# A change to a kernel

A Trainium2 kernel in raw Bass. Each change is traced through the code before it is run; then its result is given, and at the end why.

## The inputs

From the reference program:

~~~python
D_MODEL = 1024
BATCH = 1
SEQ = 256
DEPTH = 2
CHUNK = 64
N_PREV_CHUNKS = 8
BAND = CHUNK * (N_PREV_CHUNKS + 1)
MAX_REL = 128
HEAD_DIM = 64
MIX_WIDTH = D_MODEL
D_SB = MIX_WIDTH // 2
D_CA = MIX_WIDTH - D_SB
H_SB = D_SB // HEAD_DIM
H_CA = D_CA // HEAD_DIM
SB_QBLOCK = 128
D_FF = int(round(8 * D_MODEL / 3 / 256)) * 256
FFN_RESIDUAL = 0.5
ALPHA = (2 * DEPTH) ** 0.25
BETA_INIT = (8 * DEPTH) ** -0.25
LN_EPS = 1e-5
RMS_EPS = 1e-6
kernel_name = "hybrid_stickbreak_chunkattn_macaron_deepnorm"
_drawn_inputs = setup_inputs
def setup_inputs(seed: int = 0) -> dict:
    key = jax.random.key(seed)
    ks = jax.random.split(key, 32)
    f32 = jnp.float32
    L, D, F = DEPTH, D_MODEL, D_FF
    std_d = D ** -0.5
    std_f = F ** -0.5
    def nrm(k, shape, std):
        return jax.random.normal(k, shape, f32) * std
    def gain(k, shape):
        return 1.0 + 0.02 * jax.random.normal(k, shape, f32)
    x = jax.random.normal(ks[0], (BATCH, SEQ, D), f32)
    w_in = jnp.concatenate([
        nrm(ks[1], (L, D, D_SB), std_d),
        nrm(ks[2], (L, D, D_SB), std_d),
        nrm(ks[3], (L, D, D_SB), std_d * BETA_INIT),
        nrm(ks[4], (L, D, D_CA), std_d),
        nrm(ks[5], (L, D, D_CA), std_d),
        nrm(ks[6], (L, D, D_CA), std_d * BETA_INIT),
    ], axis=-1)
    return {
        "x": x,
        "ffn1_w_gate": nrm(ks[7], (L, D, F), std_d),
        "ffn1_w_up": nrm(ks[8], (L, D, F), std_d),
        "ffn1_w_down": nrm(ks[9], (L, F, D), std_f * BETA_INIT),
        "ln1_g": gain(ks[10], (L, D)),
        "ln1_b": 0.02 * jax.random.normal(ks[11], (L, D), f32),
        "w_in": w_in,
        "rel_bias": 0.1 * jax.random.normal(ks[12], (L, H_CA, 2 * MAX_REL + 1), f32),
        "sb_out_g": gain(ks[13], (L, D_SB)),
        "ca_out_g": gain(ks[14], (L, D_CA)),
        "w_out": nrm(ks[15], (L, MIX_WIDTH, D), MIX_WIDTH ** -0.5 * BETA_INIT),
        "ln2_g": gain(ks[16], (L, D)),
        "ln2_b": 0.02 * jax.random.normal(ks[17], (L, D), f32),
        "ffn2_w_gate": nrm(ks[18], (L, D, F), std_d),
        "ffn2_w_up": nrm(ks[19], (L, D, F), std_d),
        "ffn2_w_down": nrm(ks[20], (L, F, D), std_f * BETA_INIT),
        "ln3_g": gain(ks[21], (L, D)),
        "ln3_b": 0.02 * jax.random.normal(ks[22], (L, D), f32),
    }
def setup_inputs(seed=0):
    import zlib
    import numpy as np
    out = dict(_drawn_inputs(seed))
    spreads = {}
    factors = {}
    for name, (base, spread) in spreads.items():
        noise = np.random.default_rng([zlib.crc32(name.encode()), seed]).standard_normal(out[name].shape)
        drawn = base * np.exp(spread * noise) if base else spread * noise
        out[name] = __import__('jax').numpy.asarray(drawn.astype(out[name].dtype))
    for name, factor in factors.items():
        out[name] = (out[name] * factor).astype(out[name].dtype)
    return out
~~~

## The kernel

This version passes the check below. Parts that the changes do not touch are left out, as marked.

~~~python
from contextlib import ExitStack
import numpy as np
import concourse.bass as bass
from concourse import mybir
ALU = mybir.AluOpType
ACT = mybir.ActivationFunctionType
F32 = mybir.dt.float32
F32R = mybir.dt.float32r
I32 = mybir.dt.int32
AX_X = mybir.AxisListType.X
P = 128
D = 1024
T = 256
DEPTH = 2
F = 2816
HD = 64
HEADS = 8
MAX_REL = 128
BAND = 2 * MAX_REL + P
KC = D // P
FP = F // (2 * P)
UW = 2048
LN_EPS = 1e-5
RMS_EPS = 1e-6
# ... lines 25 to 27 left out
RSQRT_SEED = float(0x5F3759DF)
FFN_UNITS = 3 * FP
WIN_UNITS = 12
WOUT_UNITS = 4
UNITS = 2 * FFN_UNITS + WIN_UNITS + WOUT_UNITS
ATT0 = FFN_UNITS
# ... lines 34 to 40 stand in the diff
        before.append(seen[s])
        seen[s] += 1
    return order, before, seen
LN_VARIANCE, LN_STEPS = 5, 10
SLOT, FILLED, PER_LAYER = unit_slots()
W_IN = [(kind, part, half) for kind, part in (("q", 0), ("k", 0), ("q", 1), ("k", 1), ("v", 0), ("v", 1))
# ... lines 47 to 53 stand in the diff
        def sb(name, shape, dt=F32):
            return ctx.enter_context(nc.sbuf_tensor(name, shape, dt))
        def sem(name):
            return ctx.enter_context(nc.semaphore(name))
        raw = sb("raw", [P, 3, UW])
        w_hi = sb("w_hi", [P, 3, UW], F32R)
        w_lo = sb("w_lo", [P, 3, UW], F32R)
        xT_hi = sb("xT_hi", [P, KC, T], F32R)
        xT_lo = sb("xT_lo", [P, KC, T], F32R)
        xn = sb("xn", [P, 2, D])
        xa = sb("xa", [P, 2, D])
        sg = sb("sg", [P, 512])
        hf = sb("hf", [P, 512])
        h_hi = sb("h_hi", [P, 2, T], F32R)
        h_lo = sb("h_lo", [P, 2, T], F32R)
# ... lines 69 to 85 stand in the diff
        mx = sb("mx", [P, 16])
# ... lines 87 to 96 stand in the diff
        lo_ready = sem("lo_ready")
        unit_used = sem("unit_used")
        x_loaded = sem("x_loaded")
        consts = sem("consts")
        kzero = sem("kzero")
# ... lines 102 to 104 left out
        xa_done = sem("xa_done")
# ... lines 106 to 115 left out
        att_par = sem("att_par")
# ... lines 117 to 121 left out
        unit_evac = sem("unit_evac")
# ... lines 123 to 125 left out
        lz_done = sem("lz_done")
        sp_done = sem("sp_done")
        spm_done = sem("spm_done")
# ... lines 129 to 135 stand in the diff
        nm_done = sem("nm_done")
# ... lines 137 to 147 stand in the diff
        def used(l, rel):
# ... lines 149 to 154 stand in the diff
            return l * 3 + p
        block = ctx.enter_context(nc.Block())
        @block.sync
        def _(sp):
            def load(slot, n, back=3):
                sp.wait_ge(lo_ready, n + (4 - back))
                sp.dma_start(raw[:, slot, :], stream[n]).then_inc(raw_ready[slot], 16)
            sp.dma_start(xn[:, :, :], x_in.rearrange("(b p) d -> p b d", p=P)).then_inc(x_loaded, 16)
            sp.sem_inc(lo_ready, 3)
            with sp.Fori(0, DEPTH) as l:
                with sp.Fori(0, (FFN_UNITS + WIN_UNITS) // 3) as i:
                    for s in range(3):
# ... lines 167 to 174 stand in the diff
            sp.dma_start(raw[:, 0, :], stream[DEPTH * UNITS - 1]).then_inc(raw_ready[0], 16)
            for tb in range(2):
                sp.wait_ge(xn_done, 4 * 3 * DEPTH - 2 * (1 - tb))
                sp.dma_start(out[tb * P:(tb + 1) * P, :], xn[:, tb, :]).then_inc(stored, 16)
            sp.wait_ge(stored, 32)
        @block.gpsimd
        def _(pool):
            nc.gpsimd.memset(ident, 0.0).then_inc(consts, 1)
# ... lines 183 to 196 stand in the diff
            def wait_alone(semaphore, value):
                pool.wait_ge(semaphore, value)
                pool.sem_inc(pool_steps, 1)
            def scale_x(tb):
                nc.gpsimd.tensor_scalar(xa[:, tb, :], xn[:, tb, :], ALPHA, None, ALU.mult).then_inc(xa_done, 1)
            def after_ln(l, p):
                for tb in range(2):
# ... lines 204 to 226 stand in the diff
                load_lnp(l * 3 + 1)
                for b in range(7):
                    if b < 6:
                        wait_alone(sp_done, l * 6 + (b + 1))
                        causal(sp_t, b, spm_done)
                    if b > 0:
                        wait_alone(w_done, l * 6 + b)
                        causal(pr_t, b - 1, wm_done)
# ... lines 235 to 239 left out
        def _(act):
            act.sem_inc(unit_used, 3)
            def split_hi(l, rel, slot, filled):
                act.wait_ge(raw_ready[slot], l * (16 * PER_LAYER[slot]) + 16 * (filled + 1))
                act.wait_ge(unit_used, used(l, rel - 3))
# ... lines 245 to 251 stand in the diff
                    tb, half = divmod(g, 2)
                    act.wait_ge(xt_done, count * 4 + (g + 1))
                    nc.scalar.activation(xT_hi[:, 4 * half:4 * half + 4, tb * P:(tb + 1) * P],
                                         bank[g][:, :].rearrange("p (c t) -> p c t", c=4),
                                         ACT.Copy).then_inc(xhi_done, 1)
            def rstd(l, p, tb):
                n = phase(l, p) * 2 + tb
                act.wait_ge(ln_step, n * LN_STEPS + LN_VARIANCE)
                nc.scalar.activation(lt[:, tb, 0:1], mv[:, tb, 1:2], ACT.Ln, bias=eps[:, 0:1]).then_inc(lnv_done, 1)
                act.wait_ge(lnv_done, n + 1)
                nc.scalar.activation(lt[:, tb, 1:2], lt[:, tb, 0:1], ACT.Exp, scale=-0.5).then_inc(rstd_done, 1)
            def after_ln(l, p):
                for tb in range(2):
                    rstd(l, p, tb)
                    x_hi(phase(l, p + 1), (tb,))
            def ffn(l, f):
                base = FFN_BASE[f]
                first = FILLED[base:base + 3]
# ... lines 270 to 275 stand in the diff
                split_hi(l, base + 3, 0, first[0] + 1)
                def h_high(j, hi):
                    act.wait_ge(hf_done, it(l, f, j) + 1)
                    nc.scalar.activation(hi[:, :, :], hf[:, :].rearrange("p (c t) -> p c t", c=2),
                                         ACT.Copy).then_inc(hhi_done, 1)
                def step(j):
                    act.wait_ge(unit_used, used(l, base + 3 * j + 1))
# ... lines 283 to 293 left out
            def band_out(l, i):
                act.wait_ge(band_mm, l * 4 + (i + 1))
                nc.scalar.activation(band[:, 2 * i:2 * i + 2, :],
                                     bank[2 + i % 2][:, :].rearrange("p (h s) -> p h s", h=2),
                                     ACT.Copy).then_inc(band_turned, 1)
            def evacuate(l, a):
                kind, part, half = W_IN[a]
                two = bank[a % 2][:, :].rearrange("p (c t) -> p c t", c=2)
                act.wait_ge(unit_used, used(l, ATT0 + a))
                if kind == "q":
                    nc.scalar.activation(qT[:, 4 * part + 2 * half:4 * part + 2 * half + 2, :], two,
                                         ACT.Copy, scale=QSCALE).then_inc(unit_evac, 1)
                elif kind == "k":
                    h0 = 8 * part + 4 * half
                    nc.scalar.activation(kpad[0:64, h0:h0 + 4:2, :], two[0:64], ACT.Copy)
                    nc.scalar.activation(kpad[64:128, h0 + 1:h0 + 4:2, :], two[64:128],
                                         ACT.Copy).then_inc(unit_evac, 1)
                else:
                    c0 = 512 * part + 256 * half
                    nc.scalar.activation(v[:, :, c0:c0 + 256], two, ACT.Copy).then_inc(unit_evac, 1)
            def log_keep(l, b):
                e = ez[:, b % 2, :]
                act.wait_ge(z_done, l * 6 + (b + 1))
                if b >= 2:
                    act.wait_ge(sp_done, l * 6 + (b - 1))
                nc.scalar.activation(e, Z[b % 2][:, :], ACT.Abs).then_inc(az_done, 1)
                act.wait_ge(az_done, l * 6 + (b + 1))
                nc.scalar.activation(e, e, ACT.Exp, scale=-1.0).then_inc(ez_done, 1)
                act.wait_ge(ez_done, l * 6 + (b + 1))
# ... lines 323 to 352 stand in the diff
                split_hi_at(l, ATT0 + 2)
                for a in range(3):
                    evacuate(l, a)
                    split_hi_at(l, ATT0 + a + 3)
                evacuate(l, 3)
                log_keep(l, 0)
                split_hi_at(l, ATT0 + 6)
                for b in range(5):
# ... lines 361 to 363 left out
                    if b == 4:
                        softmax_exp(l, 0)
                    split_hi_at(l, ATT0 + 7 + b)
                softmax_exp(l, 1)
                evacuate(l, 9)
# ... lines 369 to 390 stand in the diff
                x_hi(phase(l, 1), (0,))
                band_out(l, 0)
                band_out(l, 1)
# ... lines 394 to 396 left out
                x_hi(phase(l, 1), (1,))
# ... lines 398 to 402 left out
        def _(dve):
            def split_lo(l, rel, slot):
                dve.wait_ge(hi_ready, l * UNITS + (rel + 1))
                nc.vector.tensor_tensor(w_lo[:, slot, :], raw[:, slot, :], w_hi[:, slot, :].bitcast(F32),
                                        ALU.subtract).then_inc(lo_ready, 1)
            def x_lo(count):
                for g in range(4):
                    tb, half = divmod(g, 2)
                    dve.wait_ge(xhi_done, count * 4 + (g + 1))
                    part = slice(4 * half, 4 * half + 4), slice(tb * P, (tb + 1) * P)
# ... lines 413 to 416 left out
            def layer_norm(l, p):
                scale = 1.0 if p == 1 else 0.5
                dve.wait_ge(lnp_ready, phase(l, p) * 16 + 16)
                for tb in range(2):
                    n = phase(l, p) * 2 + tb
                    k = [0]
                    def done(ins):
                        k[0] += 1
                        ins.then_inc(ln_step, 1)
# ... lines 426 to 428 left out
                    dve.wait_ge(xa_done, n + 1)
# ... lines 430 to 455 left out
                    for cols in halves:
                        nc.vector.scalar_tensor_tensor(out=xn[:, tb, cols], in0=xn[:, tb, cols],
                                                       scalar=lt[:, tb, 4:5], in1=lnp[:, 1, cols],
                                                       op0=ALU.mult, op1=ALU.add).then_inc(xn_done, 1)
            def ffn(l, f):
                base = FFN_BASE[f]
                def gated(step, rel, first=False):
                    if not first:
                        dve.wait_ge(hlo_done, step)
                    dve.wait_ge(silu_done, step + 1)
                    dve.wait_ge(unit_used, used(l, base + rel))
                    nc.vector.tensor_tensor(hf[:, :], sg[:, :], bank[1][:, :], ALU.mult).then_inc(hf_done, 1)
                def h_low(step, hi, lo):
                    dve.wait_ge(hhi_done, step + 1)
# ... lines 470 to 475 left out
                def step(j):
# ... lines 477 to 480 left out
                with dve.Fori(0, FP - 2) as j:
                    step(j)
                    split_lo(l, base + 3 * j + 6, 0)
                step(FP - 2)
                h_low(it(l, f, FP - 1), hl_hi, hl_lo)
                split_lo(l, base + FFN_UNITS, 0)
            def split_lo_at(l, rel):
# ... lines 488 to 566 stand in the diff
                    split_lo_at(l, ATT0 + rel)
                softplus(l, 0)
                split_lo_at(l, ATT0 + 6)
                dve.wait_ge(band_ready, l + 1)
                for b in range(5):
                    softplus(l, b + 1)
# ... lines 573 to 595 stand in the diff
            split_lo(0, 0, 0)
            x_lo(0)
            with dve.Fori(0, DEPTH) as l:
                ffn(l, 0)
                layer_norm(l, 0)
                x_lo(phase(l, 1))
# ... lines 602 to 608 left out
        def _(pe):
# ... lines 610 to 613 left out
            def columns(l, rel, slot, out_bank, halves=(0, 1)):
                pe.wait_ge(lo_ready, split(l, rel))
                for c in halves:
                    for kc in range(KC):
                        w = slice(kc * 256 + c * P, kc * 256 + (c + 1) * P)
                        last = three(out_bank[:, c * T:(c + 1) * T], (w_hi[:, slot, w], w_lo[:, slot, w]),
                                     (xT_hi[:, kc, :], xT_lo[:, kc, :]), kc == 0, kc == KC - 1)
                if halves[-1] == 1:
                    last.then_inc(unit_used, 1)
            def rows(l, rel, slot, out_bank, halves=(0, 1)):
                pe.wait_ge(lo_ready, split(l, rel))
                for tb in halves:
                    for kc in range(KC):
                        w = slice(kc * 256, (kc + 1) * 256)
                        t = slice(tb * P, (tb + 1) * P)
                        last = three(out_bank[:, tb * 256:(tb + 1) * 256], (xT_hi[:, kc, t], xT_lo[:, kc, t]),
                                     (w_hi[:, slot, w], w_lo[:, slot, w]), kc == 0, kc == KC - 1)
                if halves[-1] == 1:
                    last.then_inc(unit_used, 1)
            def down(slot, hi, lo, c0, tbs, start=False, stop=False, halves=(0, 1)):
                for tb in tbs:
                    for half in halves:
                        for c in range(2):
                            w = slice(c * D + half * 512, c * D + half * 512 + 512)
                            t = slice(tb * P, (tb + 1) * P)
                            last = three(Y[tb][half][:, :], (hi[:, c0 + c, t], lo[:, c0 + c, t]),
# ... lines 640 to 642 left out
            def turn_x(tb, count=None, band_turned_by=None):
                if band_turned_by is not None:
                    pe.wait_ge(band_turned, band_turned_by)
                for half in range(2):
                    if count is not None:
                        pe.wait_ge(xn_done, (count - 1) * 4 + (2 * tb + half + 1))
                    for q in range(4):
                        c = (4 * half + q) * P
                        last = nc.tensor.transpose(bank[2 * tb + half][:, q * P:(q + 1) * P],
                                                   xn[:, tb, c:c + P], ident)
                    last.then_inc(xt_done, 1)
            def turn_band(l):
                pe.wait_ge(att_par, (l + 1) * 32)
# ... lines 656 to 666 stand in the diff
                for kh in range(2):
                    pe.wait_ge(xlo_done, count * 4 + (3 + kh))
                    for c in range(2):
                        for kc in range(4 * kh, 4 * kh + 4):
                            w = slice(kc * 256 + c * P, kc * 256 + (c + 1) * P)
                            o = bank[0][:, c * T:(c + 1) * T]
                            plain(o, w_hi[:, 0, w], xT_hi[:, kc, :], start=kc == 0 and c == 0)
                            plain(o, w_hi[:, 0, w], xT_lo[:, kc, :])
                            last = plain(o, w_lo[:, 0, w], xT_hi[:, kc, :], stop=kc == KC - 1)
                last.then_inc(unit_used, 1)
            def plain(o, w, x, start=False, stop=False):
                return nc.tensor.matmul(o, w, x, start=start, stop=stop, skip_group_check=True)
            def last_used(n):
                pe.wait_ge(y_done, n * 4 + 4)
                pe.sem_inc(unit_used, 1)
            def ffn(l, f, count):
                base = FFN_BASE[f]
# ... lines 684 to 690 left out
                def step(j, start):
                    gate_up(j)
                    pe.wait_ge(hlo_done, it(l, f, j) + 1)
                    pe.wait_ge(lo_ready, split(l, base + 3 * j + 4))
                    down(1, h_hi, h_lo, 0, (0, 1), start=start).then_inc(unit_used, 1)
# ... lines 696 to 700 left out
                pe.wait_ge(lo_ready, split(l, base + FFN_UNITS - 2))
                for tb in range(2):
                    last = down(1, h_hi, h_lo, 0, (tb,))
                    if tb == 1:
                        last.then_inc(unit_used, 1)
                    if tb == 0:
                        pe.wait_ge(hlo_done, it(l, f, FP))
                        pe.wait_ge(lo_ready, split(l, base + FFN_UNITS - 1))
# ... lines 709 to 711 left out
            def sb_scores(l, b):
                kb, heads = SB_BANKS[b]
                if b == 0:
                    pe.wait_ge(unit_evac, l * WIN_UNITS + 4)
                if b >= 2:
                    pe.wait_ge(w_done, l * 6 + (b - 1))
                m = 512 // len(heads)
                for i, h in enumerate(heads):
                    last = plain(Z[b % 2][:, i * m:(i + 1) * m], kpad[:, h, kb * P:(kb + 1) * P],
                                 qT[:, h // 2, T - m:T], start=i == 0)
                last.then_inc(z_done, 1)
            def sb_sums(l, b):
# ... lines 724 to 748 stand in the diff
                    pe.wait_ge(unit_evac, l * WIN_UNITS + 8)
                else:
                    pe.wait_ge(sa_done, l * 6 + b)
                m = 512 // len(heads)
                for i, h in enumerate(heads):
                    last = plain(bank[6][:, i * m:(i + 1) * m], qT[:, 4 + h // 2, qb * P:(qb + 1) * P],
# ... lines 755 to 791 stand in the diff
                f = rows if W_IN[a][0] == "v" else columns
                f(l, ATT0 + a, SLOT[ATT0 + a], bank[a % 2], halves)
            def attention(l):
                first_columns(l, ATT0, phase(l, 1))
# ... lines 796 to 811 left out
                w_in(l, 9, (1,))
                sb_sums(l, 5)
# ... lines 814 to 839 stand in the diff
                    for half in range(2):
                        d = down(SLOT[rels[2]], xT_hi, xT_lo, 4, (tb,), halves=(half,))
                        if (tb, half) == (1, 1):
# ... lines 843 to 849 stand in the diff
            with pe.Fori(0, DEPTH) as l:
                ffn(l, 0, phase(l, 0))
                turn_x(0, phase(l, 1))
                turn_band(l)
                turn_x(1, phase(l, 1), (l + 1) * 4)
                attention(l)
                turn_x(0, phase(l, 2))
# ... lines 857 to 862 left out
_ARGS = ["x", "ffn1_w_gate", "ffn1_w_up", "ffn1_w_down", "ln1_g", "ln1_b", "w_in", "rel_bias", "sb_out_g",
# ... lines 864 to 869 left out
def weight_stream(ins):
    units = []
    for l in range(DEPTH):
        for f in ("ffn1", "ffn2"):
# ... lines 874 to 879 left out
            if f == "ffn1":
                w = column_units(ins["w_in"][l])
                units += [w[6 * part + 2 * "qkv".index(kind) + half] for kind, part, half in W_IN]
                units += list(row_units(ins["w_out"][l]))
    return np.stack(units)
def kernel(**inputs):
    import concourse.bacc as bacc
    from concourse.bass_utils import run_bass_kernel_spmd
    ins = {k: np.asarray(inputs[k]) for k in _ARGS}
# ... lines 889 to 895 stand in the diff
        "x": ins["x"].reshape(T, D),
        "stream": weight_stream(ins),
        "ln_gb": ln,
        "mix_g": mix,
        "rel_band": rel,
    }
    arrays = {k: np.ascontiguousarray(a) for k, a in arrays.items()}
# ... lines 903 to 908 left out
~~~

## The check

Each version is built for the chip and then run in the instruction-level simulator with its race detector on. The run must end, and the outputs must be finite and agree with the reference within bounds. A version can fail by a data race, a semaphore race, a deadlock, NaN or inf, wrong values, a read of memory that it has not written, or a refusal by the build. The simulator fills memory that was never written with NaN and refuses most reads of bytes that still belong to an earlier tile. The race detector takes semaphore waits and drains, with what follows from them, as order. Queue order serves between TensorE's matmuls and transposes, except in the row-tile case below; on another engine it does not order a compute instruction's write after an earlier compute instruction's read, whatever the distance. It also counts as data races, when nothing orders them, two engines on one PSUM bank and 32-partition quadrant, reads included; two matmuls from different row tiles of one tiling mode into one bank and quadrant; and two Pool instructions in which different Q7 cores both read or both write the same 16 partitions, the cores being counted from each operand's start partition. A wait on an engine's compute instruction covers its earlier compute instructions. Most reads of SBUF or PSUM bytes last written under another tensor's name are refused, padding included.

## Change 1, to the kernel above

~~~diff
--- before.py
+++ after.py
@@ -34,7 +34,7 @@
 FFN_BASE = (0, FFN_UNITS + WIN_UNITS + WOUT_UNITS)
 def unit_slots():
     order = [n % 3 for n in range(FFN_UNITS)]
-    order += [a % 3 for a in range(WIN_UNITS)] + [(2 + a) % 3 for a in range(WOUT_UNITS)]
+    order += [a % 3 for a in range(WIN_UNITS)] + [1, 0, 2, 1]
     order += [n % 3 for n in range(FFN_UNITS)]
     seen, before = [0, 0, 0], []
     for s in order:
@@ -47,7 +47,13 @@
         for half in range(2)]
 SB_BANKS = [(1, (0, 1, 2, 3)), (0, (0, 1)), (0, (2, 3)), (1, (4, 5, 6, 7)), (0, (4, 5)), (0, (6, 7))]
 SB_LATER = {1: 0, 2: 0, 4: 3, 5: 3}
-CA_BANKS = [(0, (0, 1, 2, 3)), (0, (4, 5, 6, 7)), (1, (0, 1)), (1, (2, 3)), (1, (4, 5)), (1, (6, 7))]
+CA_BANKS = [(0, (0, 1, 2, 3)), (1, (0, 1)), (1, (2, 3)), (0, (4, 5, 6, 7)), (1, (4, 5)), (1, (6, 7))]
+def sb_view(tile, b):
+    kb, heads = SB_BANKS[b]
+    return tile[:, heads[0]:heads[-1] + 1, T:T + P] if kb else tile[:, heads[0]:heads[-1] + 1, 0:T]
+def ca_view(tile, b):
+    qb, heads = CA_BANKS[b]
+    return tile[:, heads[0]:heads[-1] + 1, P:P + T] if qb else tile[:, heads[0]:heads[-1] + 1, 0:P]
 def trunk(nc, x_in, stream, ln_gb, mix_g, rel_band, out):
     ctx = ExitStack()
     with ctx:
@@ -69,17 +75,17 @@
         hl_hi = sb("hl_hi", [P, 2, T], F32R)
         hl_lo = sb("hl_lo", [P, 2, T], F32R)
         lnp = sb("lnp", [P, 2, D])
-        mixg = sb("mixg", [P, D])
+        mixg = sb("mixg", [P, KC])
         band = sb("band", [P, HEADS, T])
         qT = sb("qT", [P, 8, T])
         kpad = sb("kpad", [P, 16, T])
         v = sb("v", [P, 2, D])
         ez = sb("ez", [P, 2, 512])
-        sp_t = sb("sp_t", [P, 6, 512])
-        pr_t = sb("pr_t", [P, 6, 512])
-        table = sb("table", [P, 4, P])
-        ident, neg_tri, neg_one, flip = (table[:, i, :] for i in range(4))
-        eps = sb("eps", [P, 1])
+        sp_t = sb("sp_t", [P, HEADS, T + P])
+        pr_t = sb("pr_t", [P, HEADS, T + P])
+        table = sb("table", [P, 5, P])
+        ident, neg_tri, neg_one, flip, head_mean = (table[:, i, :] for i in range(5))
+        eps = sb("eps", [P, 2])
         stats = sb("stats", [P, 2, 2, 6])
         mv = sb("mv", [P, 2, 2])
         lt = sb("lt", [P, 2, 5])
@@ -87,10 +93,10 @@
         nmx = sb("nmx", [P, 16])
         se = sb("se", [P, 16])
         rinv = sb("rinv", [P, 16])
-        hn = sb("hn", [P, 6, 16])
         bank = [ctx.enter_context(nc.psum_tensor(f"bank{i}", [P, 512], F32)) for i in range(8)]
         Y = [[bank[4], bank[5]], [bank[6], bank[7]]]
         Z = [bank[2], bank[3]]
+        SS = [bank[2], bank[3]]
         O = [[bank[4], bank[5]], [bank[0], bank[1]]]
         raw_ready = [sem(f"raw_ready{s}") for s in range(3)]
         hi_ready = sem("hi_ready")
@@ -129,7 +135,6 @@
         c_done = sem("c_done")
         w_done = sem("w_done")
         wm_done = sem("wm_done")
-        oa_done = sem("oa_done")
         t_done = sem("t_done")
         sa_done = sem("sa_done")
         mx_done = sem("mx_done")
@@ -137,11 +142,14 @@
         p_done = sem("p_done")
         x_done = sem("x_done")
         pt_done = sem("pt_done")
-        vb_done = sem("vb_done")
-        hn_sq = sem("hn_sq")
-        hn_step = sem("hn_step")
-        mixed_done = sem("mixed_done")
-        mt_done = sem("mt_done")
+        rinv_done = sem("rinv_done")
+        pn_done = sem("pn_done")
+        o_done = sem("o_done")
+        sq_done = sem("sq_done")
+        ss_done = sem("ss_done")
+        lnr_done = sem("lnr_done")
+        rr_done = sem("rr_done")
+        mix_done = sem("mix_done")
         mhi_done = sem("mhi_done")
         mlo_done = sem("mlo_done")
         stored = sem("stored")
@@ -149,6 +157,10 @@
             return l * UNITS + (rel + 4)
         def split(l, rel):
             return l * UNITS + (rel + 4)
+        def flat(tile):
+            return tile[:, :, :].rearrange("p a b -> p (a b)")
+        def by_head(psum, heads):
+            return psum[:, :].rearrange("p (h s) -> p h s", h=len(heads))
         def it(l, f, j):
             return l * (2 * FP) + (f * FP) + j
         def phase(l, p):
@@ -167,8 +179,10 @@
                         load(s, l * UNITS + i * 3 + s)
                 for a in range(WOUT_UNITS):
                     rel = ATT0 + WIN_UNITS + a
-                    load(SLOT[rel], l * UNITS + rel, back=1 if a == 0 else 3)
-                with sp.Fori(0, FFN_UNITS // 3) as i:
+                    load(SLOT[rel], l * UNITS + rel, back=2 if a == 0 else 3)
+                for s in range(3):
+                    load(s, l * UNITS + FFN_BASE[1] + s, back=2 if s == 1 else 3)
+                with sp.Fori(1, FFN_UNITS // 3) as i:
                     for s in range(3):
                         load(s, l * UNITS + FFN_BASE[1] + i * 3 + s)
             sp.wait_ge(lo_ready, DEPTH * UNITS + 1)
@@ -183,14 +197,20 @@
             nc.gpsimd.memset(neg_tri, -1.0).then_inc(consts, 1)
             nc.gpsimd.memset(neg_one, -1.0).then_inc(consts, 1)
             nc.gpsimd.memset(flip, 0.0).then_inc(consts, 1)
-            nc.gpsimd.memset(eps[:, :], LN_EPS).then_inc(consts, 1)
-            pool.wait_ge(consts, 5)
+            nc.gpsimd.memset(eps[:, 0:1], LN_EPS).then_inc(consts, 1)
+            nc.gpsimd.memset(eps[:, 1:2], RMS_EPS).then_inc(consts, 1)
+            nc.gpsimd.memset(head_mean, 0.0).then_inc(consts, 1)
+            pool.wait_ge(consts, 7)
             nc.gpsimd.affine_select(out=ident, in_=ident, compare_op=ALU.not_equal, fill=1.0,
                                     base=0, pattern=[[-1, P]], channel_multiplier=1).then_inc(consts, 1)
             nc.gpsimd.affine_select(out=neg_tri, in_=neg_tri, compare_op=ALU.is_ge, fill=0.0,
                                     base=0, pattern=[[-1, P]], channel_multiplier=1).then_inc(consts, 1)
             nc.gpsimd.affine_select(out=flip, in_=flip, compare_op=ALU.not_equal, fill=1.0,
                                     base=1 - P, pattern=[[1, P]], channel_multiplier=1).then_inc(consts, 1)
+            pool.wait_ge(consts, 10)
+            nc.gpsimd.memset(head_mean[0:HD, 0:HD], 1.0 / HD).then_inc(consts, 1)
+            pool.wait_ge(consts, 11)
+            nc.gpsimd.memset(head_mean[HD:P, HD:P], 1.0 / HD).then_inc(consts, 1)
             nc.gpsimd.memset(kpad[:, :, :], 0.0).then_inc(kzero, 1)
             def load_lnp(n):
                 pool.dma_start(lnp[:, :, :], ln_gb[n].partition_broadcast(P)).then_inc(lnp_ready, 16)
@@ -204,23 +224,18 @@
                     wait_alone(xn_done, phase(l, p) * 4 + (2 * tb + 2))
                     scale_x(tb)
             def causal(tiles, b, done):
-                kb, heads = SB_BANKS[b]
-                if kb == 1:
-                    view = tiles[:, b, :].rearrange("p (h t) -> p h t", h=4)
-                else:
-                    view = tiles[:, b, :].rearrange("p (h t) -> p h t", h=2)[:, :, 0:P]
+                view = sb_view(tiles, b)[:, :, 0:P]
                 nc.gpsimd.affine_select(out=view, in_=view, compare_op=ALU.is_gt, fill=0.0, base=0,
-                                        pattern=[[0, len(heads)], [1, P]],
+                                        pattern=[[0, len(SB_BANKS[b][1])], [1, P]],
                                         channel_multiplier=-1).then_inc(done, 1)
             load_lnp(0)
             pool.wait_ge(x_loaded, 16)
             scale_x(0)
             scale_x(1)
             with pool.Fori(0, DEPTH) as l:
-                pool.dma_start(mixg[:, :], mix_g[l].partition_broadcast(P)).then_inc(att_par, 16)
+                pool.dma_start(mixg[:, :], mix_g[l]).then_inc(att_par, 16)
                 src = bass.AP(rel_band.tensor, l * (HEADS * BAND), [[1, P], [BAND, HEADS], [1, T]])
-                pool.dma_start(sp_t[:, 0:4, :].rearrange("p a t -> p (a t)").rearrange(
-                    "p (h s) -> p h s", h=HEADS), src).then_inc(att_par, 16)
+                pool.dma_start(flat(sp_t)[:, 0:HEADS * T].rearrange("p (h s) -> p h s", h=HEADS), src).then_inc(att_par, 16)
                 wait_alone(band_turned, (l + 1) * 4)
                 nc.gpsimd.memset(band[0:64, :, 192:256], NEG).then_inc(band_ready, 1)
                 after_ln(l, 0)
@@ -245,7 +260,7 @@
                 nc.scalar.activation(w_hi[:, slot, :], raw[:, slot, :], ACT.Copy).then_inc(hi_ready, 1)
             def split_hi_at(l, rel):
                 if rel == ATT0 + WIN_UNITS:
-                    act.wait_ge(unit_used, used(l, rel - 1))
+                    act.wait_ge(unit_used, used(l, rel - 2))
                 split_hi(l, rel, SLOT[rel], FILLED[rel])
             def x_hi(count, tbs=(0, 1)):
                 for g in [2 * tb + half for tb in tbs for half in range(2)]:
@@ -270,6 +285,8 @@
                 def silu(j, rel):
                     act.wait_ge(unit_used, used(l, base + rel))
                     nc.scalar.activation(sg[:, :], bank[0][:, :], ACT.Silu).then_inc(silu_done, 1)
+                if f == 1:
+                    act.wait_ge(unit_used, used(l, base - 1))
                 split_hi(l, base + 1, 1, first[1])
                 split_hi(l, base + 2, 2, first[2])
                 silu(0, 0)
@@ -323,30 +340,34 @@
                 nc.scalar.activation(e, e, ACT.Ln, bias=1.0).then_inc(lz_done, 1)
             def weights(l, b):
                 act.wait_ge(c_done, l * 6 + (b + 1))
-                nc.scalar.activation(pr_t[:, b, :], Z[b % 2][:, :], ACT.Exp).then_inc(w_done, 1)
+                nc.scalar.activation(sb_view(pr_t, b), by_head(Z[b % 2], SB_BANKS[b][1]), ACT.Exp).then_inc(w_done, 1)
             def softmax_exp(l, b):
                 qb, heads = CA_BANKS[b]
-                n = 512 // len(heads)
                 act.wait_ge(nm_done, l * 6 + (b + 1))
                 for i, h in enumerate(heads):
                     c = 8 * qb + h
-                    s = sp_t[:, b, i * n:(i + 1) * n]
+                    s = ca_view(sp_t, b)[:, i, :]
                     last = nc.scalar.activation(s, s,
                                                 ACT.Exp, bias=nmx[:, c:c + 1], accum_out=se[:, c:c + 1])
                 last.then_inc(p_done, 1)
-            def square(l, part):
-                act.wait_ge(vb_done if part else oa_done, (l + 1) * (6 if part else 1))
+            def square(l, part, i):
+                g = l * 4 + (2 * part + i)
+                act.wait_ge(o_done, g + 1)
                 if part == 1:
-                    act.wait_ge(mixed_done, l * 4 + 2)
-                for qb in range(2):
-                    nc.scalar.activation(ez[:, qb, :], O[part][qb][:, :], ACT.Square).then_inc(hn_sq, 1)
+                    act.wait_ge(mix_done, g - 1)
+                nc.scalar.activation(ez[:, i, :], O[part][i][:, :], ACT.Square).then_inc(sq_done, 1)
+            def head_rstd(l, part, i):
+                g = l * 4 + (2 * part + i)
+                act.wait_ge(ss_done, g + 1)
+                nc.scalar.activation(ez[:, i, :], SS[i][:, :], ACT.Ln, bias=eps[:, 1:2]).then_inc(lnr_done, 1)
+                act.wait_ge(lnr_done, g + 1)
+                nc.scalar.activation(ez[:, i, :], ez[:, i, :], ACT.Exp, scale=-0.5).then_inc(rr_done, 1)
             def mixed_hi(l, part):
-                for qb in range(2):
-                    g = 2 * part + qb
-                    act.wait_ge(mt_done, l * 4 + (g + 1))
-                    nc.scalar.activation(xT_hi[:, 4 * part:4 * part + 4, qb * P:(qb + 1) * P],
-                                         bank[2 + qb][:, :].rearrange("p (c t) -> p c t", c=4),
-                                         ACT.Copy).then_inc(mhi_done, 1)
+                act.wait_ge(unit_used, used(l, ATT0 + WIN_UNITS - 1))
+                for i in range(2):
+                    act.wait_ge(mix_done, l * 4 + (2 * part + i + 1))
+                    c = slice(4 * part + 2 * i, 4 * part + 2 * i + 2)
+                    nc.scalar.activation(xT_hi[:, c, :], qT[:, c, :], ACT.Copy).then_inc(mhi_done, 1)
             def attention(l):
                 act.wait_ge(kzero, 1)
                 split_hi_at(l, ATT0 + 1)
@@ -369,22 +390,28 @@
                 weights(l, 5)
                 softmax_exp(l, 2)
                 softmax_exp(l, 3)
+                square(l, 0, 0)
+                square(l, 0, 1)
+                softmax_exp(l, 4)
                 evacuate(l, 10)
-                square(l, 0)
-                softmax_exp(l, 4)
+                head_rstd(l, 0, 0)
+                head_rstd(l, 0, 1)
+                split_hi_at(l, ATT0 + 12)
                 softmax_exp(l, 5)
+                split_hi_at(l, ATT0 + 13)
                 evacuate(l, 11)
-                split_hi_at(l, ATT0 + 12)
-                square(l, 1)
                 mixed_hi(l, 0)
-                split_hi_at(l, ATT0 + 13)
+                square(l, 1, 0)
                 split_hi_at(l, ATT0 + 14)
+                square(l, 1, 1)
+                head_rstd(l, 1, 0)
+                head_rstd(l, 1, 1)
                 mixed_hi(l, 1)
                 split_hi_at(l, ATT0 + 15)
                 split_hi_at(l, ATT0 + 16)
             split_hi(0, 0, 0, 0)
             x_hi(0)
-            act.wait_ge(consts, 8)
+            act.wait_ge(consts, 12)
             with act.Fori(0, DEPTH) as l:
                 ffn(l, 0)
                 rstd(l, 0, 0)
@@ -488,79 +515,47 @@
                 split_lo(l, rel, SLOT[rel])
             def softplus(l, b):
                 dve.wait_ge(lz_done, l * 6 + (b + 1))
-                nc.vector.scalar_tensor_tensor(out=sp_t[:, b, :], in0=Z[b % 2][:, :], scalar=0.0,
-                                               in1=ez[:, b % 2, :], op0=ALU.max,
-                                               op1=ALU.add).then_inc(sp_done, 1)
+                nc.vector.scalar_tensor_tensor(out=sb_view(sp_t, b), in0=by_head(Z[b % 2], SB_BANKS[b][1]),
+                                               scalar=0.0, in1=by_head(ez[:, b % 2, :], SB_BANKS[b][1]),
+                                               op0=ALU.max, op1=ALU.add).then_inc(sp_done, 1)
             def scores(l, b):
                 qb, heads = CA_BANKS[b]
                 n, m = len(heads), 512 // len(heads)
-                s = sp_t[:, b, :].rearrange("p (h s) -> p h s", h=n)
+                s = ca_view(sp_t, b)
                 c = slice(8 * qb + heads[0], 8 * qb + heads[0] + n)
                 dve.wait_ge(t_done, l * 6 + (b + 1))
-                nc.vector.tensor_tensor(s, bank[6][:, :].rearrange("p (h s) -> p h s", h=n),
+                nc.vector.tensor_tensor(s, by_head(bank[6], heads),
                                         band[:, heads[0]:heads[0] + n, T - m:T], ALU.add).then_inc(sa_done, 1)
                 dve.wait_ge(sa_done, l * 6 + (b + 1))
                 nc.vector.tensor_reduce(mx[:, c], s, AX_X, ALU.max).then_inc(mx_done, 1)
                 dve.wait_ge(mx_done, l * 6 + (b + 1))
                 nc.vector.tensor_scalar(nmx[:, c], mx[:, c], -1.0, None, ALU.mult).then_inc(nm_done, 1)
+            def normalise(l, b):
+                qb, heads = CA_BANKS[b]
+                c = slice(8 * qb + heads[0], 8 * qb + heads[-1] + 1)
+                s = ca_view(sp_t, b)
+                dve.wait_ge(p_done, l * 6 + (b + 1))
+                nc.vector.reciprocal(rinv[:, c], se[:, c]).then_inc(rinv_done, 1)
+                dve.wait_ge(rinv_done, l * 6 + (b + 1))
+                r = rinv[:, c].unsqueeze(2).to_broadcast([P, len(heads), 512 // len(heads)])
+                nc.vector.tensor_tensor(s, s, r, ALU.mult).then_inc(pn_done, 1)
             def turned(l, b):
                 dve.wait_ge(x_done, l * 6 + (b + 1))
-                nc.vector.tensor_copy(sp_t[:, b, :], bank[7][:, :]).then_inc(pt_done, 1)
-            HN_STEPS = (17, 21)
-            def head_norm(l, part):
-                k = [0]
-                def link(ins, wait=True):
-                    k[0] += 1
-                    ins.then_inc(hn_step, 1)
-                    if wait:
-                        dve.wait_ge(hn_step, l * sum(HN_STEPS) + (part * HN_STEPS[0] + k[0]))
-                def heads(t):
-                    return t.rearrange("p (h d) -> p h d", h=HEADS)
-                cols = slice(512 * part, 512 * part + 512)
-                if part == 1:
-                    dve.wait_ge(p_done, (l + 1) * 6)
-                    link(nc.vector.reciprocal(rinv[:, :], se[:, :]))
-                    link(nc.vector.tensor_tensor(hn[:, 2, :], rinv[:, :], rinv[:, :], ALU.mult))
-                for qb in range(2):
-                    dve.wait_ge(hn_sq, l * 4 + (2 * part + qb + 1))
-                    link(nc.vector.tensor_reduce(hn[:, 0, 8 * qb:8 * qb + 8], heads(ez[:, qb, :]), AX_X,
-                                                 ALU.add), wait=qb == 1)
-                if part == 1:
-                    link(nc.vector.tensor_tensor(hn[:, 0, :], hn[:, 0, :], hn[:, 2, :], ALU.mult))
-                link(nc.vector.tensor_scalar(hn[:, 1, :], hn[:, 0, :], 1.0 / HD, RMS_EPS, ALU.mult, ALU.add))
-                link(nc.vector.tensor_scalar(hn[:, 2, :], hn[:, 1, :], -0.5, None, ALU.mult))
-                link(nc.vector.tensor_scalar(hn[:, 3, :].bitcast(I32), hn[:, 1, :].bitcast(I32), 1, None,
-                                             ALU.logical_shift_right))
-                link(nc.vector.tensor_scalar(hn[:, 4, :].bitcast(I32), hn[:, 3, :].bitcast(I32), -1.0,
-                                             RSQRT_SEED, ALU.mult, ALU.add))
-                y = 4
-                for step in range(3):
-                    link(nc.vector.tensor_tensor(hn[:, 3, :], hn[:, y, :], hn[:, y, :], ALU.mult))
-                    link(nc.vector.tensor_tensor(hn[:, 3, :], hn[:, 3, :], hn[:, 2, :], ALU.mult))
-                    link(nc.vector.scalar_tensor_tensor(out=hn[:, 9 - y, :], in0=hn[:, 3, :], scalar=1.5,
-                                                        in1=hn[:, y, :], op0=ALU.add, op1=ALU.mult))
-                    y = 9 - y
-                if part == 1:
-                    link(nc.vector.tensor_tensor(hn[:, y, :], hn[:, y, :], rinv[:, :], ALU.mult))
-                if part == 0:
-                    dve.wait_ge(xa_done, phase(l, 1) * 2 + 2)
-                    dve.wait_ge(att_par, (l + 1) * 32)
-                for qb in range(2):
-                    r = hn[:, y, 8 * qb:8 * qb + 8].unsqueeze(2).to_broadcast([P, HEADS, HD])
-                    link(nc.vector.tensor_tensor(heads(xn[:, qb, cols]), heads(O[part][qb][:, :]), r, ALU.mult),
-                         wait=qb == 1)
-                for qb in range(2):
-                    nc.vector.tensor_tensor(xn[:, qb, cols], xn[:, qb, cols], mixg[:, cols],
-                                            ALU.mult).then_inc(mixed_done, 1)
-                assert k[0] == HN_STEPS[part], k
+                nc.vector.tensor_copy(ca_view(sp_t, b), by_head(bank[7], CA_BANKS[b][1])).then_inc(pt_done, 1)
+            def mix(l, part):
+                for i in range(2):
+                    dve.wait_ge(rr_done, l * 4 + (2 * part + i + 1))
+                    for k in range(2):
+                        c = 4 * part + 2 * i + k
+                        last = nc.vector.scalar_tensor_tensor(
+                            out=qT[:, c, :], in0=O[part][i][:, k * T:(k + 1) * T], scalar=mixg[:, c:c + 1],
+                            in1=ez[:, i, k * T:(k + 1) * T], op0=ALU.mult, op1=ALU.mult)
+                    last.then_inc(mix_done, 1)
             def mixed_lo(l, part):
-                for qb in range(2):
-                    g = 2 * part + qb
-                    dve.wait_ge(mhi_done, l * 4 + (g + 1))
-                    where = slice(4 * part, 4 * part + 4), slice(qb * P, (qb + 1) * P)
-                    nc.vector.tensor_tensor(xT_lo[:, where[0], where[1]],
-                                            bank[2 + qb][:, :].rearrange("p (c t) -> p c t", c=4),
-                                            xT_hi[:, where[0], where[1]].bitcast(F32),
+                for i in range(2):
+                    dve.wait_ge(mhi_done, l * 4 + (2 * part + i + 1))
+                    c = slice(4 * part + 2 * i, 4 * part + 2 * i + 2)
+                    nc.vector.tensor_tensor(xT_lo[:, c, :], qT[:, c, :], xT_hi[:, c, :].bitcast(F32),
                                             ALU.subtract).then_inc(mlo_done, 1)
             def attention(l):
                 for rel in range(1, 6):
@@ -573,23 +568,29 @@
                     if b == 4:
                         scores(l, 0)
                     split_lo_at(l, ATT0 + 7 + b)
+                normalise(l, 0)
                 scores(l, 1)
+                turned(l, 0)
                 scores(l, 2)
-                turned(l, 0)
+                normalise(l, 1)
+                turned(l, 1)
                 scores(l, 3)
-                turned(l, 1)
+                normalise(l, 2)
+                normalise(l, 3)
+                turned(l, 2)
                 scores(l, 4)
-                turned(l, 2)
+                normalise(l, 4)
+                turned(l, 3)
                 scores(l, 5)
-                turned(l, 3)
-                head_norm(l, 0)
+                mix(l, 0)
+                split_lo_at(l, ATT0 + 12)
+                normalise(l, 5)
                 turned(l, 4)
+                split_lo_at(l, ATT0 + 13)
                 turned(l, 5)
-                split_lo_at(l, ATT0 + 12)
                 mixed_lo(l, 0)
-                split_lo_at(l, ATT0 + 13)
-                head_norm(l, 1)
                 split_lo_at(l, ATT0 + 14)
+                mix(l, 1)
                 mixed_lo(l, 1)
                 split_lo_at(l, ATT0 + 15)
                 split_lo_at(l, ATT0 + 16)
@@ -656,11 +657,11 @@
                 for i in range(4):
                     if i >= 2:
                         pe.wait_ge(band_turned, l * 4 + (i - 1))
-                    nc.tensor.matmul(bank[2 + i % 2][:, :], flip, sp_t[:, i, :], start=True,
+                    nc.tensor.matmul(bank[2 + i % 2][:, :], flip, flat(sp_t)[:, i * 512:(i + 1) * 512], start=True,
                                      stop=True).then_inc(band_mm, 1)
             def keep_warm(count):
                 for i in range(count):
-                    nc.tensor.matmul(bank[3][:, :], ident, table[:, :, :].rearrange("p a b -> p (a b)"),
+                    nc.tensor.matmul(bank[3][:, :], ident, flat(table)[:, 0:512],
                                      start=True, stop=True)
             def first_columns(l, rel, count):
                 pe.wait_ge(lo_ready, split(l, rel))
@@ -724,25 +725,30 @@
                 kb, heads = SB_BANKS[b]
                 z = Z[b % 2]
                 pe.wait_ge(spm_done, l * 6 + (b + 1))
-                last = plain(z[:, :], neg_tri, sp_t[:, b, :], stop=kb == 1)
+                last = plain(z[:, :], neg_tri, sb_view(sp_t, b), stop=kb == 1)
                 if kb == 0:
-                    for i, h in enumerate(heads):
-                        j = SB_BANKS[SB_LATER[b]][1].index(h)
-                        last = plain(z[:, i * T + P:(i + 1) * T], neg_one,
-                                     sp_t[:, SB_LATER[b], j * P:(j + 1) * P], stop=i == len(heads) - 1)
+                    last = plain(by_head(z, heads)[:, :, P:T], neg_one, sp_t[:, heads[0]:heads[-1] + 1, T:T + P],
+                                 stop=True)
                 last.then_inc(c_done, 1)
-            def sb_values(l, b):
-                _, heads = SB_BANKS[b]
-                pe.wait_ge(wm_done, l * 6 + (b + 1))
-                pe.wait_ge(unit_evac, l * WIN_UNITS + 10)
-                for i, h in enumerate(heads):
-                    j = SB_BANKS[SB_LATER[b]][1].index(h)
-                    o = slice(h * HD, (h + 1) * HD)
-                    plain(O[0][0][:, o], pr_t[:, b, i * T:i * T + P], v[:, 0, o], start=True, stop=True)
-                    plain(O[0][1][:, o], pr_t[:, b, i * T + P:(i + 1) * T], v[:, 0, o], start=True)
-                    last = plain(O[0][1][:, o], pr_t[:, SB_LATER[b], j * P:(j + 1) * P], v[:, 1, o], stop=True)
-                if b == 5:
-                    last.then_inc(oa_done, 1)
+            def values(l, part, i):
+                w = (pr_t, sp_t)[part]
+                if part == 0:
+                    pe.wait_ge(wm_done, l * 6 + 3 * (i + 1))
+                    pe.wait_ge(unit_evac, l * WIN_UNITS + (9 + i))
+                else:
+                    pe.wait_ge(pt_done, l * 6 + 3 * (i + 1))
+                    pe.wait_ge(unit_evac, l * WIN_UNITS + (11 + i))
+                for h in range(4 * i, 4 * i + 4):
+                    rows_of = slice((h % 2) * HD, (h % 2 + 1) * HD)
+                    c = (h // 2 % 2) * T
+                    d = slice(512 * part + h * HD, 512 * part + (h + 1) * HD)
+                    plain(O[part][i][rows_of, c:c + T], v[:, 0, d], w[:, h, 0:T], start=True)
+                    last = plain(O[part][i][rows_of, c + P:c + T], v[:, 1, d], w[:, h, T:T + P], stop=True)
+                last.then_inc(o_done, 1)
+            def head_means(l, part):
+                for i in range(2):
+                    pe.wait_ge(sq_done, l * 4 + (2 * part + i + 1))
+                    plain(SS[i][:, :], head_mean, ez[:, i, :], start=True, stop=True).then_inc(ss_done, 1)
             def ca_scores(l, b):
                 qb, heads = CA_BANKS[b]
                 if b == 0:
@@ -755,37 +761,15 @@
                                  kpad[:, 8 + h, 0:m], start=True, stop=True)
                 last.then_inc(t_done, 1)
             def ca_turn(l, b):
-                pe.wait_ge(p_done, l * 6 + (b + 1))
+                pe.wait_ge(pn_done, l * 6 + (b + 1))
                 if b > 0:
                     pe.wait_ge(pt_done, l * 6 + b)
+                n = 512 // len(CA_BANKS[b][1]) // P
                 for q in range(4):
+                    c = (q % n) * P
                     last = nc.tensor.transpose(bank[7][:, q * P:(q + 1) * P],
-                                               sp_t[:, b, q * P:(q + 1) * P], ident)
+                                               ca_view(sp_t, b)[:, q // n, c:c + P], ident)
                 last.then_inc(x_done, 1)
-            def ca_values(l, b):
-                qb, heads = CA_BANKS[b]
-                n = qb + 1
-                pe.wait_ge(pt_done, l * 6 + (b + 1))
-                if b == 0:
-                    pe.wait_ge(unit_evac, (l + 1) * WIN_UNITS)
-                for i, h in enumerate(heads):
-                    o = slice(h * HD, (h + 1) * HD)
-                    for kb in range(n):
-                        c = (i * n + kb) * P
-                        last = plain(O[1][qb][:, o], sp_t[:, b, c:c + P],
-                                     v[:, kb, 512 + h * HD:512 + (h + 1) * HD], start=kb == 0, stop=kb == n - 1)
-                last.then_inc(vb_done, 1)
-            def turn_mixed(l, part):
-                for qb in range(2):
-                    g = 2 * part + qb
-                    pe.wait_ge(mixed_done, l * 4 + (g + 1))
-                    if part == 1:
-                        pe.wait_ge(mlo_done, l * 4 + 2)
-                    for q in range(4):
-                        c = (4 * part + q) * P
-                        last = nc.tensor.transpose(bank[2 + qb][:, q * P:(q + 1) * P], xn[:, qb, c:c + P],
-                                                   ident)
-                    last.then_inc(mt_done, 1)
             def w_in(l, a, halves=(0, 1)):
                 if a >= 2 and halves[0] == 0:
                     pe.wait_ge(unit_evac, l * WIN_UNITS + (a - 1))
@@ -814,26 +798,27 @@
                 ca_turn(l, 1)
                 ca_scores(l, 3)
                 w_in(l, 10, (0,))
-                for b in (1, 2, 4, 5):
-                    sb_values(l, b)
+                values(l, 0, 0)
+                values(l, 0, 1)
                 ca_turn(l, 2)
                 ca_scores(l, 4)
                 w_in(l, 10, (1,))
+                head_means(l, 0)
                 ca_turn(l, 3)
                 ca_scores(l, 5)
                 w_in(l, 11, (0,))
                 ca_turn(l, 4)
                 w_in(l, 11, (1,))
                 ca_turn(l, 5)
-                for b in range(6):
-                    ca_values(l, b)
-                turn_mixed(l, 0)
+                values(l, 1, 0)
+                values(l, 1, 1)
                 rels = [ATT0 + WIN_UNITS + i for i in range(WOUT_UNITS)]
-                pe.wait_ge(mlo_done, l * 4 + 2)
                 for i in range(2):
+                    pe.wait_ge(mlo_done, l * 4 + (i + 1))
                     pe.wait_ge(lo_ready, split(l, rels[i]))
                     down(SLOT[rels[i]], xT_hi, xT_lo, 2 * i, (0, 1), start=i == 0).then_inc(unit_used, 1)
-                turn_mixed(l, 1)
+                    if i == 0:
+                        head_means(l, 1)
                 pe.wait_ge(mlo_done, (l + 1) * 4)
                 pe.wait_ge(lo_ready, split(l, rels[3]))
                 for tb in range(2):
@@ -843,7 +828,7 @@
                             d.then_inc(unit_used, 1)
                         down(SLOT[rels[3]], xT_hi, xT_lo, 6, (tb,), stop=True, halves=(half,)).then_inc(y_done, 1)
                 last_used(phase(l, 1))
-            pe.wait_ge(consts, 8)
+            pe.wait_ge(consts, 12)
             pe.wait_ge(x_loaded, 16)
             turn_x(0)
             turn_x(1)
@@ -889,7 +874,7 @@
     ln = np.stack([np.stack([ins[f"ln{i}_{k}"] for k in "gb"], 1) for i in (1, 2, 3)], 1)
     ln = ln.reshape(DEPTH * 3, 2, D)
     ln = np.concatenate([ln, ln[:1]])
-    mix = np.concatenate([ins["sb_out_g"], ins["ca_out_g"]], 1)
+    mix = np.concatenate([ins["sb_out_g"], ins["ca_out_g"]], 1).reshape(DEPTH, KC, P).transpose(0, 2, 1)
     flipped = ins["rel_bias"][:, :, ::-1]
     rel = np.concatenate([np.repeat(flipped[:, :, :1], P - 1, axis=2), flipped], 2)
     arrays = {
~~~

### Trace

1. Hunks in order.
- `unit_slots`: W_out slots become `[1, 0, 2, 1]`.
- `CA_BANKS` reordered; `sb_view`, `ca_view` added.
- `mixg` [P, 8], `sp_t`/`pr_t` [P, 8, 384], `table` gains `head_mean`, `eps` [P, 2], `hn` removed, `SS` = banks 2, 3.
- Semaphores: new `rinv_done`, `pn_done`, `o_done`, `sq_done`, `ss_done`, `lnr_done`, `rr_done`, `mix_done`.
- `flat`, `by_head` helpers.
- SP: `back=2` for rel 45 and for rel 50.
- Pool: more memsets, `consts` reaches 12, `causal` through `sb_view`, new `mixg` and band DMAs.
- ACT: slot waits, `weights`, `softmax_exp`, `square`, `head_rstd`, `mixed_hi`, new order.
- DVE: `normalise`, `mix`, `mixed_lo`, `head_norm` removed, new order.
- PE: `sb_sums`, `values`, `head_means`, `ca_turn`, W_out loop.
- Host: `mix` transposed to [DEPTH, P, KC].

2. Slots. FP = 11, FFN_UNITS = 33, ATT0 = 33, W_out is rel 45..48, FFN2 starts at 49. Slots: 42:0, 43:1, 44:2, 45:1, 46:0, 47:2, 48:1, 49:0, 50:1, 51:2. Previous user of the slot: 45←43 (2 back), 46←42 (4), 47←44, 48←45, 49←46, 50←48 (2 back), 51←47 (4). `load` waits `lo_ready >= n + (4 - back)`; with the preset 3, `back=2` means `split_lo` of n−2 is done. It is set for exactly 45 and 50. ACT waits `used(l, rel - 2)` for 45 and `used(l, base - 1)` = unit 48 for 50. `last_used` gives unit 48's increment after `y_done`, from PE alone, so that wait can be met. Slot reuse closes.

3. Constants. 7 memsets, 3 selects, 2 memsets: 12, matching `wait_ge(consts, 12)` on ACT and PE. The block memsets follow waits at 10 and 11, after the zero fill. `keep_warm` reads columns 0:512, the first four tables. SBUF growth: `pr_t` and `sp_t` stay 3072 floats, `mixg` shrinks by about 4 KiB.

4. Views. `sb_view` b=0: heads 0..3 × 128 columns at 256:384; b=1: heads 0..1 × 256 columns. `sb_sums` for kb=0 reads `sp_t[heads, T:T+P]`, masked by `causal` of b=0 or 3, earlier on Pool than the awaited `spm_done`. `ca_view` b=0 writes heads 0..3, columns 0:128; b=1 writes heads 0..1, columns 128:384. After `ca_turn`, q = 0..3 for b=1 gives (head 0, kb0), (head 0, kb1), (head 1, kb0), (head 1, kb1). So per head columns 0:256 hold kb0 for both query blocks and 256:384 hold kb1, as `values` reads them.

5. Does `scores` overwrite `sp_t` under a pending `sb_sums` read? `scores(l, 0)` touches heads 0..3, read by `sb_sums` 0..2; `softplus(l, 5)` before it depends on `sb_scores` 5, which waits `w_done >= 4`, after `c_done` 4. `scores(l, 3)` touches heads 4..7 and waits `t_done` 4; `ca_scores(l, 3)` stands after `sb_sums(l, 5)` on PE, where matmuls complete in order.

6. Deadlock test, layer 0. PE `ca_turn 1` needs `pn_done` 2, `pt_done` 1: DVE gives `turned 0`, `normalise 1` after `softmax_exp 1`. `ca_scores 3` needs `sa_done` 3 from `scores 2`. ACT `softmax_exp 3` needs `scores 3`, which precedes `normalise 2`. `values 0,*` need `unit_evac` 9, 10, given before. `w_in(10,(1,))`, then `head_means 0` needs both squares, which need only `o_done` 1, 2. DVE `turned 3` needs `ca_turn 3`, after `head_means 0`: available. `mix 0` needs `head_rstd`, after `softmax_exp 4` and `evacuate 10`: available. `split_hi` 45 needs unit 43 and load 45 (`split_lo` 43). ACT `square 1,0`, `split_hi` 47, `square 1,1` precede `head_means 1`; `mix 1` follows. `split_hi` 48 needs unit 45, done at i=0. No cycle in the printed order; `ca_turn 0` and `ca_scores 1, 2` stand in lines left out.

7. `ez`. `square(l,0,i)` overwrites it after `o_done`, which follows `wm_done` ← `w_done` ← `c_done` ← `spm_done` ← `sp_done`: the `softplus` reads are done. `head_rstd` waits `ss_done` g+1, the matmul that read `ez[:, i]`. Part 1 waits `mix_done >= g - 1`: g=2 gives 1, g=3 gives 2, the `mix` reads of `ez[:, 0]` and `ez[:, 1]`.

8. PSUM banks. Bank 4/5: ACT `square` reads, DVE `mix` reads after `rr_done`. W_out `down` writes them after `mlo_done` ← `mhi_done` ← `mix_done` 1; `down` i=0 covers banks 4..7, but of `mlo_done` it waits only for >= 1. Is bank 5's read by `mix` i=1 ordered? Yes: `mixed_lo` stands after the whole of `mix(l, 0)` on DVE, and a wait covers earlier instructions; `turned 5` (bank 7) and `scores 5` (bank 6) are covered too. Banks 2/3: `head_means 0` follows `sq_done`, on ACT after `weights 5`; `head_means 1` follows `sq_done` 3, after both `head_rstd` of part 0. Banks 0/1: `values 1,i` waits `unit_evac` 11+i, the evacuation of bank i. FFN2 reuse follows `mlo_done` 4.

9. `values` accumulation. Head 0: partitions 0:64, columns 0:256, `start=True`, then the add on 128:256. Head 2 clears the bank's bits on the same quadrants after head 0's group ended; the Trainium skill's "PSUM — Partial Sum Buffer" states that this clears bits, not data. Odd heads write from partition 64, a column tile; both operands start at partition 0, one row tile.

10. `qT` overwritten by `mix`. Chunks 0..3 were read by `sb_scores`, before `ss_done` on PE. Chunks 4..7 were read by `ca_scores` 0 to 5, before `head_means 1`. The ACT `evacuate` writes precede `rr_done`. Next layer's `evacuate` waits `unit_used` past W_out, which followed `mlo_done` 4. `mixed_hi` overwrites `xT_hi` after `used(l, 44)`; `xT_lo` follows through `mhi_done`.

11. Removed wait `dve.wait_ge(att_par, ...)`. `mix` reads `mixg`; PE `turn_band` waits `att_par >= (l+1)*32`, and `ss_done` → `rr_done` carries it. The layer-1 `mixg` DMA follows Pool's `xn_done` waits, later on DVE than `mix`. The removed `xa_done` wait guarded `xn` writes that are gone.

12. `normalise`. `reciprocal` reads `se[:, c]` after `p_done` on the last activation; the multiply waits `rinv_done`. `turned b` overwrites `s` after `x_done` ← `pn_done`. `nmx`, `se` columns 8·qb+h are disjoint per b.

13. Operands. `mix`: one PSUM tensor input, SBUF scalar and `in1` at partition 0. `mixg[p, c]` is channel c·128+p; chunk 4·part+2i+k holds heads 4i+2k, 4i+2k+1 in partition halves, matching `rows_of`. `head_mean` gives the per-head mean of squares; exp(−0.5·ln(mean+eps)) is the RMS factor. On a three-dimensional strided matmul output or an fp32 output at partition 64, the Trainium skill does not forbid the form; each stays within one bank.

14. Weighing. No race, cycle or index fault was followed to a failure. The riskiest new access is `down` i=0 writing banks 4..7 under `pe.wait_ge(mlo_done, l * 4 + (i + 1))`, closed by that wait together with DVE's order. Residual risk lies in the builder's handling of the strided matmul operands and in omitted lines. A pass is expected.

Verdict before the run: it passes the check (chance of passing: 72 in 100).

### Result

The version failed with a data race.

~~~text
RaceCondition: Serialization hazard (Pool instruction with Q7 core 0 writing SBUF partitions 64-79 then Pool instruction with Q7 core 4 writing SBUF partitions 64-79): the earlier instruction is Pool instruction #17 and engine Pool is only synchronized with Pool instructions through #16 when the current instruction issues; two Q7 cores both reading, or both writing, the same 16 SBUF partitions at the same time can corrupt data and hang the Pool engine (seen on trn2 hardware). Make the Pool engine wait for the earlier instruction's completion before it issues the current one.
Earlier instruction:
I-220 :  PL Memset wait:S[consts]>=11 out=[dt.float32@table_set+41536:[[640, 64], [1, 64]]] mode=Const constant=1015021568  update:S[consts]++1
Current instruction:
I-221 :  PL Memset out=[dt.float32@kpad_set:[[4096, 128], [1, 4096]]] mode=Const constant=0  update:S[kzero]++1
~~~

## Trying a fix

The message names two Pool instructions with no completion wait between them. The earlier, I-220, is the second block memset, `nc.gpsimd.memset(head_mean[HD:P, HD:P], 1.0 / HD)`. Its operand starts at partition 64, and the Q7 cores are counted from there, so core 0 writes partitions 64-79. The current one, I-221, is `nc.gpsimd.memset(kpad[:, :, :], 0.0)`. It starts at partition 0, so 64 / 16 = 4 makes core 4 the writer of the same 64-79. Pool has waited only for `consts` 11, which ends before I-220. The added memset at partition 64 set the fault off. A repair can make Pool wait for I-220, whose increment makes `consts` 12, before it issues the `kpad` memset. That wait keeps the table. The other printed Pool compute operands start at partition 0.

~~~diff
--- before.py
+++ after.py
@@ -212,4 +212,5 @@
             pool.wait_ge(consts, 11)
             nc.gpsimd.memset(head_mean[HD:P, HD:P], 1.0 / HD).then_inc(consts, 1)
+            pool.wait_ge(consts, 12)
             nc.gpsimd.memset(kpad[:, :, :], 0.0).then_inc(kzero, 1)
             def load_lnp(n):
~~~

Seven memsets, three selects and two block memsets give exactly 12, so the wait can be met and orders I-220 before I-221. No count changes, and ACT and PE already wait for 12. The run stopped in the setup, so the new attention schedule is still untested: the matmuls into partitions 64 to 127, the reordered slots and the lines left out could hide a second fault. The traced orders hold on a second reading, which favours a pass. Chance of passing: 74 in 100.

The patched version passed the check.

The run confirms the cause and that the rest of change 1 passes the check with the wait in place; the patched version was not run on a chip. The patch cures the fault: `pool.wait_ge(consts, 12)` is a real completion order between the two memsets. It gives up only their overlap in the setup and keeps every part of the change. The printed lines show no other place to mend.

## Why change 1 failed

The deciding rule comes from the check's description: two Pool instructions in which different Q7 cores write the same 16 partitions need an order, with the cores counted from each operand's start partition. It goes by partitions, so it does not matter that the two memsets write different tensors. Before the change, the Pool instructions ahead of the `kpad` memset all started at partition 0, so each core kept its own partitions. The Trainium skill's "GPSIMD Engine Reference" agrees that consecutive Pool instructions are no barrier between cores. The message reports corruption and hangs seen on trn2; this pair was not run on a chip.

The trace in hindsight. Step 3 visited the place and stopped one line short: "The block memsets follow waits at 10 and 11, after the zero fill." It checked what precedes each `head_mean` memset, not what follows the last one, although the hunk prints the `kpad` memset directly below with no `pool.wait_ge` between.

The wait at 11 between the two block memsets is not what this rule asks for: they write partitions 0-63 and 64-127, so they share no 16 partitions. The pair that needed a wait is the last block memset and the `kpad` memset after it.

Step 14's "No race, cycle or index fault was followed to a failure" inherits the gap. The count of 12 in step 3 is right. Step 7's chain is too short for `square(l, 0, 0)`: `values(l, 0, 0)` waits only `wm_done` 3, which reaches the `softplus` reads up to b = 3 even with Pool's program order counted, while `softplus(l, 4)` also reads `ez[:, 0]`. Its conclusion still holds, because `weights(l, 5)`, earlier on ACT, waits `c_done` 6, which follows `sp_done` 6. The patched version keeps the lines of the other steps unchanged.

To carry over. When a change adds a Pool compute instruction whose operand starts at another partition than those of its neighbours, count the Q7 cores of each instruction before and after it from that instruction's own operand start. Wherever different cores both write, or both read, the same 16 partitions, even in different tensors, the later instruction must be ordered after the earlier one's completion.
